# A change to a kernel

A Trainium2 kernel in Tile. Each change is traced through the code before it is run; then its result is given, and at the end why.

## The inputs

From the reference program:

~~~python
D_MODEL = 1024
BATCH = 1
SEQ = 128
DEPTH = 2
DEC_BATCH = 1
DEC_SEQ = 512
PAST_LEN = 256
GRID_W = 64
N_MIXERS = 2
N_HYENA_LAYERS = (DEPTH + 1) // 2
N_ATTN_LAYERS = DEPTH // 2
N_HEADS = 8
N_KV_HEADS = 2
HEAD_DIM = 128
QKV_DIM = (N_HEADS + 2 * N_KV_HEADS) * HEAD_DIM
Q_BLOCK = 128
ROPE_THETA = 10000.0
QK_EPS = 1e-6
HYENA_ORDER = 2
POS_EMB_DIM = 33
FILTER_WIDTH = 64
N_INNER_MLPS = 2
FAST_DECAY_PCT = 0.3
SLOW_DECAY_PCT = 1.5
DECAY_TARGET = 1e-2
MOD_SHIFT = 0.0
D_FF = 2816
LN_EPS = 1e-5
N_MOD = 6
DN_ALPHA = (2 * DEPTH) ** 0.25
DN_BETA = (8 * DEPTH) ** -0.25
kernel_name = 'hybrid_hyena_gqa_diffusion_step'
F32 = jnp.float32
~~~

The reference program's inputs, by name, type and shape:

~~~text
x_prompt: float32 [1, 128, 1024]
x_sample: float32 [1, 512, 1024]
cache_k: float32 [1, 1, 256, 2, 128]
cache_v: float32 [1, 1, 256, 2, 128]
c: float32 [1, 1024]
c_ctx: float32 [1024]
w_mod: float32 [2, 1024, 6144]
b_mod: float32 [2, 6144]
ln_g: float32 [2, 2, 1024]
ln_b: float32 [2, 2, 1024]
hy_in_w: float32 [1, 1024, 3072]
hy_in_b: float32 [1, 3072]
hy_short_w: float32 [1, 3, 3072]
hy_short_b: float32 [1, 3072]
hy_pos_w1: float32 [1, 33, 64]
hy_pos_b1: float32 [1, 64]
hy_pos_w2: float32 [1, 2, 64, 64]
hy_pos_b2: float32 [1, 2, 64]
hy_pos_wout: float32 [1, 64, 2048]
hy_freq: float32 [1, 64]
hy_filt_bias: float32 [1, 1024]
hy_out_w: float32 [1, 1024, 1024]
hy_out_b: float32 [1, 1024]
at_qkv_w: float32 [1, 1024, 1536]
at_qkv_b: float32 [1, 1536]
at_q_gain: float32 [1, 128]
at_k_gain: float32 [1, 128]
at_o_w: float32 [1, 1024, 1024]
at_o_b: float32 [1, 1024]
ff_in_w: float32 [2, 1024, 5632]
ff_in_b: float32 [2, 5632]
ff_conv_w: float32 [2, 3, 5632]
ff_conv_b: float32 [2, 5632]
ff_out_w: float32 [2, 2816, 1024]
ff_out_b: float32 [2, 1024]
~~~

## The kernel

This version passes the check below. Parts that the changes do not touch are left out, as marked.

~~~python
import math
from contextlib import ExitStack
import numpy as np
import concourse.bacc as bacc
import concourse.bass as bass
import concourse.tile as tile
from concourse import bass_utils, mybir
from concourse.masks import make_identity
F32 = mybir.dt.float32
F32R = mybir.dt.float32r
AF = mybir.ActivationFunctionType
ALU = mybir.AluOpType
AX = mybir.AxisListType
P = 128
D = 1024
KD = D // P
L = 512
LC = 128
NT = L + LC
FF = 2816
KF = FF // P
WC = 644
WO = 642
C0 = 514
ALPHA = 4.0 ** 0.25
# ... lines 26 to 33 left out
LAT3 = (0, 1, 2)
REST = (3, 4)
ALL5 = (0, 1, 2, 3, 4)
def shape_constants():
    f4 = np.float32
    def pos(n):
# ... lines 40 to 44 left out
        lo, hi = math.log(1e-2) / 1.5, math.log(1e-2) / 0.3
# ... lines 46 to 71 left out
    cols = np.tile(np.arange(64), L // 64).astype(f4)
# ... lines 73 to 81 left out
def laid_out(x):
    def col(a):
        return a.reshape(-1, P).T
    def dup(a):
        return np.concatenate([a, a]).reshape(P, 1)
    parts = [("c", col(x["c"])), ("cc", col(x["c_ctx"])), ("bm0", col(x["b_mod"][0])), ("bm1", col(x["b_mod"][1])),
# ... lines 88 to 95 stand in the diff
    for k, a in parts:
        COLS[k] = (n, n + a.shape[1])
        n += a.shape[1]
    out = {"cols": np.concatenate([a for _, a in parts], 1)}
    fm = np.zeros((P, 4, P), np.float32)
    w1, w2 = x["hy_pos_w1"][0], x["hy_pos_w2"][0]
    for r in range(2):
        fm[64 * r:64 * r + 33, 0, 64 * r:64 * r + 64] = w1
        fm[64 * r:64 * r + 64, 1, 64 * r:64 * r + 64] = w2[0]
        fm[64 * r:64 * r + 64, 2 + r, :] = np.concatenate([w2[1], w2[1]], 1)
# ... lines 106 to 111 stand in the diff
    out["xr"] = xt
    out["w_mod"] = x["w_mod"]
    out["hy_in"] = x["hy_in_w"][0].reshape(KD, P, 12, 256).transpose(2, 1, 0, 3)
    out["ff_in"] = x["ff_in_w"].reshape(2, KD, P, KF, 256).transpose(0, 3, 2, 1, 4)
    out["hy_out"] = x["hy_out_w"][0].reshape(KD, P, D).transpose(1, 0, 2)
    out["at_o"] = x["at_o_w"][0].reshape(KD, P, D).transpose(1, 0, 2)
    out["ff_out"] = x["ff_out_w"].reshape(2, KF, P, 2, 512).transpose(0, 3, 2, 1, 4)
    out["qkv"] = x["at_qkv_w"][0].reshape(KD, P, 3, 512).transpose(2, 1, 0, 3)
    out["qkv_b"] = x["at_qkv_b"]
    g = [x["at_k_gain"][0], x["at_q_gain"][0]]
    out["gains"] = np.concatenate([np.stack([a, a.reshape(64, 2)[:, ::-1].reshape(P)]) for a in g]).reshape(1, 4 * P)
    out["ck"] = x["cache_k"][0, 0].transpose(2, 1, 0)
    out["cv"] = x["cache_v"][0, 0].reshape(2, P, 256).transpose(1, 0, 2)
# ... lines 125 to 130 stand in the diff
        self.n = 0
        self.cst = self.pool(ctx, "cst")
        self.wp = self.pool(ctx, "wp")
        self.sp = self.pool(ctx, "sp")
        self.open_psum()
        self.dram = ctx.enter_context(tc.tile_pool(name="dram", bufs=1, space=bass.MemoryType.DRAM))
    def uid(self, s):
        self.n += 1
        return f"{s}_{self.n}"
    def pool(self, stack, name, side=None, bufs=1, space=None):
        kw = {"space": space} if space else {}
        return stack.enter_context(self.tc.tile_pool(name=name, bufs=bufs, side=side, reuse_waits="tile", **kw))
    def open_psum(self):
        self.psum_stack = ExitStack()
        self.p1 = self.pool(self.psum_stack, "p1", bufs=8, space=bass.MemoryType.PSUM)
    def ps1(self):
        return self.p1.tile([P, 512], F32, tag="p1", name=self.uid("p1"))
    def raw(self, shape):
        return self.wp.tile(shape, F32, tag="raw", name=self.uid("raw"), bufs=3)
# ... lines 150 to 156 stand in the diff
        self.nc.scalar.copy(out=hi, in_=full)
        (lo_eng or self.nc.vector).tensor_tensor(out=lo, in0=full, in1=hi.bitcast(F32), op=ALU.subtract)
    def mm3(self, out, sh, sl, mh, ml, start, stop):
        mm = self.nc.tensor.matmul
        mm(out, lhsT=sh, rhs=mh, start=start, stop=False)
        mm(out, lhsT=sh, rhs=ml, start=False, stop=False)
        mm(out, lhsT=sl, rhs=mh, start=False, stop=stop)
    def vec(self, name):
        a, b = COLS[name]
        return self.cols[:, a:b]
    def setup(self):
        nc, io, cst = self.nc, self.io, self.cst
        self.cols = cst.tile([P, io["cols"].shape[1]], F32, name="cols")
# ... lines 170 to 189 left out
    def ln_g(self, l, j):
        return self.vec("ln_g")[:, (2 * l + j) * 8:(2 * l + j + 1) * 8]
    def ln_b(self, l, j):
        return self.vec("ln_b")[:, (2 * l + j) * 8:(2 * l + j + 1) * 8]
# ... lines 194 to 197 left out
    def mods_units(self, l, rounds):
        nc = self.nc
        for r in rounds:
            ps = None
            for k in range(KD):
                if ps is None:
                    ps = self.ps1()
                raw = self.raw([P, 2048])
                nc.sync.dma_start(out=raw, in_=self.io["w_mod"][l, k * P:(k + 1) * P, r * 2048:(r + 1) * 2048])
                for j in range(4):
                    nc.tensor.matmul(ps[32 * j:32 * j + 32, :], lhsT=self.condT[:, k, :],
                                     rhs=raw[:, j * 512:(j + 1) * 512], start=(k == 0), stop=(k == KD - 1),
                                     skip_group_check=True, tile_position=(0, 32 * j))
                if k == KD - 1:
                    sb = self.small([P, 512])
                    nc.scalar.copy(out=sb, in_=ps)
                    pt = self.ps1()
                    for q in range(4):
                        nc.tensor.transpose(out=pt[:, q * P:(q + 1) * P], in_=sb[:, q * P:(q + 1) * P], identity=self.ident)
                    v = pt.rearrange("p (q j i) -> p i j q", q=4, i=32)
                    for i in range(2):
                        nc.vector.tensor_tensor(
                            out=self.modsT[l][:, i, r * 16:(r + 1) * 16].rearrange("p (j q) -> p j q", q=4),
                            in0=v[:, i], in1=self.vec(f"bm{l}")[:, r * 16:(r + 1) * 16].rearrange("p (j q) -> p j q", q=4),
                            op=ALU.add)
                yield
    def to_dram_rows(self, vecs, n, name):
        nc = self.nc
        ps = self.ps1()
# ... lines 227 to 232 left out
    def derive(self, l):
        nc = self.nc
        v = self.cst.tile([P, 9, 8], F32, tag="derv", name=f"derv{l}", bufs=1)
        tmp = self.cst.tile([P, 8], F32, tag="dtmp", name=f"dtmp{l}", bufs=1)
        for i in range(2):
            nc.vector.tensor_copy(out=v[:, i, :], in_=self.mod(l, i, 2))
            nc.vector.tensor_copy(out=v[:, 2 + i, :], in_=self.mod(l, i, 5))
        nc.vector.tensor_scalar_mul(v[:, 4, :], self.ln_g(l, 0), ALPHA)
        for i in range(2):
            nc.vector.tensor_tensor(out=tmp, in0=self.mod(l, i, 5), in1=self.out_b(l, 1), op=ALU.mult)
            nc.vector.scalar_tensor_tensor(out=v[:, 5 + i, :], in0=self.ln_b(l, 0), scalar=ALPHA, in1=tmp,
                                           op0=ALU.mult, op1=ALU.add)
            if l == 0:
                nc.vector.tensor_tensor(out=v[:, 7 + i, :], in0=self.mod(0, i, 2), in1=self.out_b(0, 0), op=ALU.mult)
        n = 9 if l == 0 else 7
        self.dv = getattr(self, "dv", {})
        self.dv[l] = self.to_dram_rows(v[:, 0:n, :], n, f"dv{l}")
    def derive_next(self):
# ... lines 251 to 258 left out
        self.dn = self.to_dram_rows(v, 3, "dn")
    def h_scalars(self, g, b, l, shift, scale, name):
        nc = self.nc
        a = self.cst.tile([P, 2, 8], F32, name=name + "a")
        s = self.cst.tile([P, 2, 8], F32, name=name + "b")
        for i in range(2):
            nc.vector.tensor_tensor(out=a[:, i], in0=self.mod(l, i, scale), in1=g, op=ALU.mult)
# ... lines 266 to 277 stand in the diff
            return h[0], h[1], slice(i * P, (i + 1) * P)
        return h[2], h[3], slice((i - 3) * P, (i - 2) * P)
    def make_h(self, x, i, h, a, b):
        nc = self.nc
        hh, hl, cs = self.h_part(h, i)
# ... lines 283 to 296 left out
    def rstd(self, var, out, n, eps_col):
# ... lines 298 to 301 left out
        nc.scalar.activation(sd, ve, AF.Sqrt)
        nc.vector.reciprocal(out=out, in_=sd)
        nc.vector.tensor_tensor(out=sd, in0=out, in1=out, op=ALU.mult)
# ... lines 305 to 316 stand in the diff
        for n in range(2):
            nc.vector.bn_stats(out=st[:, n, :], in_=x[:, n * 512:(n + 1) * 512])
        mv = self.tiny([P, 2], "mv")
        nc.vector.bn_aggr(out=mv, in_=st)
# ... lines 321 to 325 left out
    def fm_load(self, w):
        raw = self.raw([P, KD, 256])
        self.nc.sync.dma_start(out=raw, in_=w)
        return raw
    def fm_weights(self, raw, half):
        wh = self.whl([P, KD, P])
        wl = self.whl([P, KD, P])
        self.split(raw[:, :, half * P:(half + 1) * P], wh, wl, self.nc.gpsimd)
        return wh, wl
    def fm_chunk(self, ws, hh, hl, n):
        ps = self.ps1()
        for k in range(KD):
            self.mm3(ps[:, :n], ws[0][:, k], ws[1][:, k], hh[:, k], hl[:, k], k == 0, k == KD - 1)
        return ps
    def fm_tile(self, raw, half, h):
        ws = self.fm_weights(raw, half)
# ... lines 342 to 354 stand in the diff
        bias = vec[:, o:o + 1]
        for dst, src in ((zs[:, 1:385], ps[0][:, 0:384]), (zs[:, 385:513], ps[1][:, 0:128]), (zs[:, 515:643], ps[1][:, 128:256])):
# ... lines 357 to 432 stand in the diff
        a = self.small([P, n])
        for i, w in enumerate(parts):
            ps = self.ps1()
            nc.tensor.matmul(ps[:, 0:320], lhsT=w, rhs=rhs, start=True, stop=True)
            nc.vector.tensor_scalar(out=a[:, 320 * i:320 * i + 320], in0=ps[:, 0:320], scalar1=b, scalar2=freq,
                                    op0=ALU.add, op1=ALU.mult)
        t = self.small([P, n])
# ... lines 440 to 447 left out
    def filter_mlp(self, fp):
        nc, io = self.nc, self.io
# ... lines 450 to 463 left out
    def filter_consts(self, fp):
        nc, io = self.nc, self.io
# ... lines 466 to 473 left out
    def filter_weights(self, fp, g):
        nc, io = self.nc, self.io
        raw = fp.tile([P, 2, 256], F32, tag="wor", name=f"wor{g}", bufs=2)
# ... lines 477 to 488 left out
    def filter_group(self, fp, g, kst, ws):
        nc = self.nc
        sh, sl, dec, fb = ws
        th, tl, tctx = [], [], None
        for t in (4, 0, 1, 2, 3):
# ... lines 494 to 497 left out
            kt = fp.tile([P, 2, 256], F32, tag="kt", name=f"kt{g}_{t}", bufs=3)
# ... lines 499 to 513 left out
        kst[g] = d
        def piece(j):
            return fp.tile([P, 512], F32, tag="K", name=f"K{g}_{j}", bufs=3)
        for part in range(2):
# ... lines 518 to 533 left out
        for part in range(2):
# ... lines 535 to 538 left out
    def first_h(self, h):
        nc = self.nc
        a, b = self.modsT[0][:, :, 8:16], self.modsT[0][:, :, 0:8]
        for k0 in range(0, KD, 3):
            m = min(3, KD - k0)
            raw = self.raw([P, m, NT])
            nc.sync.dma_start(out=raw, in_=self.io["xt"][:, k0:k0 + m])
            for j in range(m):
                k = k0 + j
                full = self.small([P, NT])
                for i, cs in ((0, slice(0, L)), (1, slice(L, NT))):
                    nc.vector.tensor_scalar(out=full[:, cs], in0=raw[:, j, cs], scalar1=a[:, i, k:k + 1],
# ... lines 551 to 557 stand in the diff
            ch = hy.tile([P, 2, 2, 256], F32R, name=f"dft{nm}h")
            cl = hy.tile([P, 2, 2, 256], F32R, name=f"dft{nm}l")
            for m in range(2):
                t = self.small([P, 2, 256])
                nc.sync.dma_start(out=t, in_=io[key][:, m])
                self.split(t, ch[:, m], cl[:, m])
# ... lines 564 to 573 left out
        def conv(part, g, half, ps=None):
# ... lines 575 to 577 left out
            return self.conv_tile(ps, self.vec("hv"), part * 8 + 2 * g + half, 24)
        class Group:
            pass
        def begin(g):
            q = Group()
            q.eo, q.uc = {}, {}
            q.K = hy.tile([P, 5, 512], F32, tag="K", name=f"Kr{g}")
# ... lines 585 to 591 stand in the diff
            nc.vector.tensor_tensor(out=uc, in0=t1[:, C0:WO], in1=tv[:, C0:WO], op=ALU.mult)
            eo = hy.tile([P, 2, 256], F32, tag="eo", name=self.uid("eo"), bufs=2)
            nc.vector.tensor_tensor(out=eo[:, 0], in0=u[:, 0], in1=u[:, 1], op=ALU.add)
# ... lines 595 to 614 left out
        def spectrum(g, q):
            eh, el, ec = q.e
            K = q.K
            zh = hy.tile([P, 4, 2, 256], F32R, tag="zh", name=self.uid("zh"))
            zl = hy.tile([P, 4, 2, 256], F32R, tag="zl", name=self.uid("zl"))
            def dft(out, m, b0):
                for f in range(2):
                    fs = slice(f * P, (f + 1) * P)
                    for t in range(2):
# ... lines 624 to 631 stand in the diff
                self.split(m1, zh[:, o].rearrange("p f c -> p (f c)"), zl[:, o].rearrange("p f c -> p (f c)"))
            pa = [self.ps1(), self.ps1()]
            dft(pa[0], 0, 0)
            dft(pa[1], 1, 2)
            product(0, 0, pa[0], 2, pa[1], ALU.add)
            product(3, 0, pa[1], 2, pa[0], ALU.subtract)
            pb = [self.ps1(), self.ps1()]
            dft(pb[0], 0, 2)
            dft(pb[1], 1, 0)
            product(2, 1, pb[0], 3, pb[1], ALU.add)
            product(1, 1, pb[1], 3, pb[0], ALU.subtract)
            pc = self.ps1()
# ... lines 644 to 651 stand in the diff
            nc.vector.tensor_tensor(out=m1[:, 1], in0=pc[:, 0:256], in1=ki, op=ALU.mult)
            nc.vector.tensor_tensor(out=m2[:, 1], in0=pc[:, 256:512], in1=kr, op=ALU.mult)
            nc.vector.tensor_tensor(out=yc[:, 0], in0=m1[:, 0], in1=m2[:, 0], op=ALU.add)
            nc.vector.tensor_tensor(out=yc[:, 1], in0=m1[:, 1], in1=m2[:, 1], op=ALU.subtract)
            return zh, zl, yc
        def inverse(g, z, x0s):
            zh, zl, yc = z
            for half in range(2):
                ct = 2 * g + half
                cs = slice(half * P, (half + 1) * P)
                ps, pc = self.ps1(), self.ps1()
                for dst, z0 in ((0, 0), (1, 2)):
                    out = ps[:, dst * 256:(dst + 1) * 256]
                    for m in range(2):
                        for f in range(2):
                            self.mm3(out, zh[:, z0 + m, f, cs], zl[:, z0 + m, f, cs], ih[:, m, f], il[:, m, f],
# ... lines 668 to 676 stand in the diff
                nc.vector.tensor_tensor(out=xy[:, ct, 0:512:2], in0=ye[:, 0], in1=x0[:, 0:512:2], op=ALU.mult)
                nc.vector.tensor_tensor(out=xy[:, ct, 511:0:-2], in0=ye[:, 1], in1=x0[:, 511:0:-2], op=ALU.mult)
                nc.vector.tensor_tensor(out=xy[:, ct, 512:640], in0=pc[:, 0:LC], in1=x0[:, C0:WO], op=ALU.mult)
# ... lines 680 to 685 stand in the diff
                first = [None] * 3
            t1 = conv(1, g, 0, first[0])
            tv = conv(2, g, 0, first[1])
            gated(q, 0, t1, tv)
# ... lines 690 to 692 left out
            turn(q, 0)
            tv = conv(2, g, 1)
            gated(q, 1, t1, tv)
# ... lines 696 to 709 stand in the diff
            got = self.fm_tiles(parts[:3], h, pending) if j == 0 else []
            for half in range(2):
                o = j + half
# ... lines 713 to 722 stand in the diff
    def attention(self, h, hstack, ap, oT, outs, pending, after):
        nc, io, tc = self.nc, self.io, self.tc
        kTh = ap.tile([P, 2, 768], F32R, name="kTh")
# ... lines 726 to 731 left out
        st = ExitStack()
        rp = self.pool(st, "rope")
        qb = rp.tile([P, 1536], F32, name="qkvb")
# ... lines 735 to 741 stand in the diff
            nc.sync.dma_start(out=g.rearrange("p a d -> p (a d)"), in_=io["gains"].broadcast_to([P, 4 * P]))
            for t, nm in enumerate(("k", "q")):
                ta = rp.tile([P, 4, P], F32, name=f"{nm}ta")
                tb = rp.tile([P, 4, P], F32, name=f"{nm}tb")
                nc.gpsimd.tensor_tensor(out=ta, in0=cs, in1=g[:, 2 * t:2 * t + 1].broadcast_to([P, 4, P]), op=ALU.mult)
                nc.gpsimd.tensor_tensor(out=tb, in0=sn, in1=g[:, 2 * t + 1:2 * t + 2].broadcast_to([P, 4, P]), op=ALU.mult)
                gains.append(g[:, 2 * t:2 * t + 1])
                tabs.append((ta, tb))
        def caches():
# ... lines 751 to 756 left out
        def act(k, toks):
            r = {}
            for i in toks:
                hh, hl, c = self.h_part(h, i)
                r[i] = (hh[:, k, c], hl[:, k, c])
            return r
        zb = {}
        def biased(c0):
            def done(i, ps):
                z = self.small([P, 4, P])
                nc.vector.tensor_tensor(out=z.rearrange("p h d -> p (h d)"), in0=ps[0], in1=qb[:, c0:c0 + 512], op=ALU.add)
# ... lines 768 to 774 stand in the diff
            nc.vector.tensor_scalar_mul(ss[:, 0:nh], ss[:, 0:nh], 1.0 / P)
            rs = self.tiny([P, nh, 1], f"rs{nh}")
            self.rstd(ss[:, 0:nh], rs.rearrange("p h o -> p (h o)"), nh, 1)
            nc.vector.tensor_tensor(out=z, in0=z, in1=rs.broadcast_to([P, nh, P]), op=ALU.mult)
            if i == 4:
                nc.vector.tensor_tensor(out=z, in0=z, in1=gains[isk].broadcast_to([P, nh, P]), op=ALU.mult)
# ... lines 781 to 793 left out
        def kv_norm(i):
# ... lines 795 to 804 left out
        def kv_turn(i):
# ... lines 806 to 810 left out
        def q_norm(n, i):
            normed(zb[n * 512, i], 4, i, 1)
        def q_turn(n, i):
            v = turn_heads(zb.pop((n * 512, i)), 4)
            nc.scalar.copy(out=qT[:, 4 * n:4 * n + 4, i * P:(i + 1) * P], in_=v)
        def plan(*items):
            d = {}
            for k, f, *a in items:
                d.setdefault(k, []).append(lambda f=f, a=a: f(*a))
# ... lines 820 to 834 stand in the diff
            pp = self.pool(st2, "pp", side="right", bufs=2)
            sp2 = self.pool(st2, "sp2", bufs=2, space=bass.MemoryType.PSUM)
            self.p1 = self.pool(st2, "spt", bufs=4, space=bass.MemoryType.PSUM)
            def context_scores(grp):
                ps = self.ps1().rearrange("p (h t) -> p h t", h=4)
                pr = pp.tile([P, 4, P], F32, tag="pc", name=self.uid("pc"), bufs=1)
# ... lines 841 to 854 left out
            def context_values(grp):
                po = self.ps1()
                nc.tensor.matmul(po, lhsT=vc[:, grp * P:(grp + 1) * P], rhs=zb["t", grp], start=True, stop=True)
                nc.scalar.copy(out=oT[:, 4 * grp:4 * grp + 4, 512:640], in_=po.rearrange("p (h t) -> p h t", h=4))
            heads = {}
# ... lines 860 to 866 stand in the diff
                s = sp2.tile([P, 2, 512], F32, tag="s", name=self.uid("s"))
                for j in range(2):
                    ks = slice(j * 384, (j + 1) * 384)
                    self.mm3(s[:, j, 0:384], qh[:, qs], ql[:, qs], kTh[:, hd // 4, ks], kTl[:, hd // 4, ks], True, True)
                pr = pp.tile([P, 2, 384], F32, tag="pr", name=self.uid("pr"), bufs=3)
# ... lines 872 to 878 left out
            def turned(u, pr, ph, pl):
                for b in range(2):
# ... lines 881 to 884 left out
                    cs = slice((u % 2) * P, (u % 2 + 1) * P)
                    self.split(v, ph[:, 3 * b:3 * b + 3, cs], pl[:, 3 * b:3 * b + 3, cs])
            def values(u, ph, pl):
                hd, qh = u // 4, (u % 4) // 2
# ... lines 889 to 897 left out
            late = None
            for u in range(32):
# ... lines 900 to 907 left out
                if late:
                    values(*late)
                    late = None
                if u % 2 == 1:
                    late = (u, ph, pl)
            values(*late)
        self.open_psum()
    def run(self, outs):
        nc, tc, io = self.nc, self.tc, self.io
        self.setup()
        hstack, xyst, hyst = (ExitStack() for _ in range(3))
        h = self.open_h(hstack)
        kst = {}
        with ExitStack() as st:
# ... lines 922 to 927 left out
            ws = self.filter_weights(fp, 0)
            for _ in m0:
                pass
            for g in range(4):
                nxt = self.filter_weights(fp, g + 1) if g < 3 else None
                self.filter_group(fp, g, kst, ws)
                ws = nxt
                if g == 1:
                    self.first_h(h)
# ... lines 937 to 954 stand in the diff
        with ExitStack() as st:
            gp = self.pool(st, "gbp", side="right")
            gb = [gp.tile([P, D], F32, name=f"gb{i}") for i in range(2)]
            for i in range(2):
# ... lines 959 to 986 stand in the diff
                self.derive_next()
            act = self.act_split(lambda k: hid[:, k], {0: 0, 1: P, 2: 2 * P, 3: 3 * P, 4: C0})
# ... lines 989 to 995 stand in the diff
                y2 = env["bc"].tile([P, D], F32, name="lnb")
                nc.sync.dma_start(out=y2, in_=io["ln_b"].broadcast_to([P, D]))
                def final(i, x):
# ... lines 999 to 1005 stand in the diff
            if l == 1:
                break
            ast = ExitStack()
# ... lines 1009 to 1019 stand in the diff
_OUTS = [(LC, D), (L, D), (LC, 256), (LC, 256)]
def kernel(**inputs):
# ... lines 1022 to 1025 left out
    io = {n[3:]: nc.dram_tensor(n, a.shape, mybir.dt.from_np(a.dtype), kind="ExternalInput").ap() for n, a in arrays.items()}
    outs = [nc.dram_tensor(f"out_{i}", s, F32, kind="ExternalOutput").ap() for i, s in enumerate(_OUTS)]
# ... lines 1028 to 1033 left out
~~~

## The check

Each version is built for the chip and then run in the instruction-level simulator with its race detector on. The run must end, and the outputs must be finite and agree with the reference within bounds. A version can fail by a data race, a semaphore race, a deadlock, NaN or inf, wrong values, a read of memory that it has not written, or a refusal by the build. The simulator fills memory that was never written with NaN and refuses most reads of bytes that still belong to an earlier tile. Tile gives a tile its slot at its first write; tiles of one tag take their slots in the order in which the code first writes them, while other ready work may be reordered; a deadlock over slots is found when the kernel is built.

## Change 1, to the kernel above

~~~diff
--- before.py
+++ after.py
@@ -88,8 +88,6 @@
              ("hv", np.concatenate([col(x["hy_in_b"]), col(x["hy_short_w"]), col(x["hy_short_b"])], 1)),
              ("ln_g", col(x["ln_g"])), ("ln_b", col(x["ln_b"])),
              ("hob", col(x["hy_out_b"])), ("aob", col(x["at_o_b"])), ("fob", col(x["ff_out_b"]))]
-    for l in range(2):
-        parts.append((f"fv{l}", np.concatenate([col(x["ff_in_b"][l]), col(x["ff_conv_w"][l]), col(x["ff_conv_b"][l])], 1)))
     parts += [("fb0", dup(x["hy_pos_b1"][0])), ("fb1", dup(x["hy_pos_b2"][0, 0])), ("fb2", dup(x["hy_pos_b2"][0, 1])),
               ("freq", dup(x["hy_freq"][0]))]
     n = 0
@@ -106,6 +104,8 @@
     out["fmat"] = fm
     wo = x["hy_pos_wout"][0].reshape(64, 2, 4, 256).transpose(0, 2, 1, 3)
     out["wout"] = np.concatenate([wo, wo], 0)
+    out["fv"] = np.stack([np.concatenate([col(x["ff_in_b"][l]), col(x["ff_conv_w"][l]), col(x["ff_conv_b"][l])], 1)
+                          for l in range(2)])
     out["filt_bias"] = x["hy_filt_bias"]
     xt = np.concatenate([x["x_sample"][0], x["x_prompt"][0]], 0)
     out["xt"] = xt.T.reshape(KD, P, NT).transpose(1, 0, 2)
@@ -125,6 +125,46 @@
     out["ln_g"] = x["ln_g"][1, 1].reshape(1, D)
     out["ln_b"] = x["ln_b"][1, 1].reshape(1, D)
     return out
+class TokenPass:
+    def __init__(self, b, act, kt, w, nn, toks, lo_eng):
+        self.b, self.act, self.kt, self.w, self.nn, self.toks, self.lo_eng = b, act, kt, w, nn, toks, lo_eng
+        self.rk, self.wk = 4 // nn, 2 // nn
+        self.parts, self.ws = {}, {}
+        self.raw = None
+        self.next = 0
+    def prep(self, k):
+        b = self.b
+        while self.next <= min(k, self.kt - 1):
+            n = self.next
+            if n % self.rk == 0:
+                m = min(self.rk, self.kt - n)
+                self.raw = b.raw([P, m, self.nn * 512])
+                b.nc.sync.dma_start(out=self.raw, in_=self.w[:, n:n + m, :])
+            if n % self.wk == 0:
+                m = min(self.wk, self.kt - n)
+                self.cur = b.whl([P, m, self.nn * 512]), b.whl([P, m, self.nn * 512])
+                b.split(self.raw[:, n % self.rk:n % self.rk + m, :], *self.cur, self.lo_eng)
+            self.ws[n] = self.cur
+            self.parts[n] = self.act(n, self.toks)
+            self.next += 1
+    def run(self, done, hooks, follow=None, ahead=1):
+        b, kt, nn = self.b, self.kt, self.nn
+        outs = {(i, n): b.ps1() for i in self.toks for n in range(nn)}
+        for k in range(kt):
+            self.prep(k)
+            for f in hooks.get(k, ()):
+                f()
+            self.prep(k + ahead)
+            if follow and k + ahead >= kt:
+                follow.prep(k + ahead - kt)
+            parts, (wh, wl) = self.parts.pop(k), self.ws.pop(k)
+            for i in self.toks:
+                ah, al = parts[i]
+                for n in range(nn):
+                    cs = slice(n * 512, (n + 1) * 512)
+                    b.mm3(outs[i, n], ah, al, wh[:, k % self.wk, cs], wl[:, k % self.wk, cs], k == 0, k == kt - 1)
+        for i in self.toks:
+            done(i, [outs[i, n] for n in range(nn)])
 class Build:
     def __init__(self, ctx, tc, io):
         self.ctx, self.tc, self.nc, self.io = ctx, tc, tc.nc, io
@@ -150,7 +190,9 @@
     def whl(self, shape):
         return self.wp.tile(shape, F32R, tag="whl", name=self.uid("whl"), bufs=6)
     def small(self, shape, dt=F32):
-        return self.sp.tile(shape, dt, tag="small", name=self.uid("small"), bufs=7)
+        return self.sp.tile(shape, dt, tag="small", name=self.uid("small"), bufs=5)
+    def act_tile(self, shape, dt=F32R):
+        return self.sp.tile(shape, dt, tag="act", name=self.uid("act"), bufs=4)
     def tiny(self, shape, tag):
         return self.cst.tile(shape, F32, tag=tag, name=self.uid(tag), bufs=2)
     def split(self, full, hi, lo, lo_eng=None):
@@ -266,12 +308,15 @@
             nc.vector.tensor_tensor(out=s[:, i], in0=self.mod(l, i, scale), in1=b, op=ALU.mult)
             nc.vector.tensor_tensor(out=s[:, i], in0=s[:, i], in1=self.mod(l, i, shift), op=ALU.add)
         return a, s
-    def bcast(self, pool, dram_row):
-        t = pool.tile([P, D], F32, tag="bc", name=self.uid("bc"), bufs=3)
+    def bcast(self, pool, dram_row, bufs=3):
+        t = pool.tile([P, D], F32, tag="bc", name=self.uid("bc"), bufs=bufs)
         self.nc.sync.dma_start(out=t, in_=dram_row.broadcast_to([P, D]))
         return t
-    def open_h(self, stack):
+    def open_h(self, stack, ffn=None):
         hp = self.pool(stack, self.uid("hp"), side="right")
+        if ffn is not None:
+            self.fv = hp.tile([P, 220], F32, name=f"fv{ffn}")
+            self.nc.sync.dma_start(out=self.fv, in_=self.io["fv"][ffn])
         return tuple(hp.tile([P, KD, n], F32R, name=self.uid(s)) for s, n in (("hhA", 384), ("hlA", 384), ("hhB", 256), ("hlB", 256)))
     def h_part(self, h, i):
         if i < 3:
@@ -305,12 +350,12 @@
         nc.vector.tensor_tensor(out=sd, in0=sd, in1=ve, op=ALU.mult)
         nc.vector.tensor_scalar(out=sd, in0=sd, scalar1=-0.5, scalar2=1.5, op0=ALU.mult, op1=ALU.add)
         nc.vector.tensor_tensor(out=out, in0=out, in1=sd, op=ALU.mult)
-    def residual(self, ps, x, g, n):
+    def residual(self, ps, x, g, n, eng):
         nc = self.nc
         t = self.small([P, 512])
         cs = slice(n * 512, (n + 1) * 512)
         nc.vector.tensor_tensor(out=t, in0=ps, in1=g[:, cs], op=ALU.mult)
-        nc.gpsimd.tensor_tensor(out=x[:, cs], in0=x[:, cs], in1=t, op=ALU.add)
+        eng.tensor_tensor(out=x[:, cs], in0=x[:, cs], in1=t, op=ALU.add)
     def layer_norm(self, x):
         nc = self.nc
         st = self.tiny([P, 2, 6], "bnst")
@@ -342,13 +387,13 @@
         return self.fm_chunk(ws, h[0], h[1], 384), self.fm_chunk(ws, h[2], h[3], 256)
     def fm_tiles(self, parts, h, pending):
         ws, a = [], []
-        for p in parts:
+        for j, p in enumerate(parts):
             ws.append(self.fm_weights(*p))
             a.append(self.fm_chunk(ws[-1], h[0], h[1], 384))
-            if pending:
+            if j and pending:
                 pending.pop(0)()
         return [(x, self.fm_chunk(w, h[2], h[3], 256)) for x, w in zip(a, ws)]
-    def conv_tile(self, ps, vec, o, stride):
+    def conv_tile(self, ps, vec, o, stride, odd=False):
         nc = self.nc
         zs = self.zs[self.nz % 3]
         self.nz += 1
@@ -357,76 +402,57 @@
             nc.scalar.activation(dst, src, AF.Identity, bias=bias)
         w = [vec[:, stride * (1 + t) + o:stride * (1 + t) + o + 1] for t in range(3)]
         cb = vec[:, 4 * stride + o:4 * stride + o + 1]
-        t = self.small([P, WO])
+        t = self.act_tile([P, WO], F32) if odd else self.small([P, WO])
         nc.gpsimd.tensor_scalar(out=t, in0=zs[:, 1:1 + WO], scalar1=w[1], scalar2=cb, op0=ALU.mult, op1=ALU.add)
         nc.vector.scalar_tensor_tensor(out=t, in0=zs[:, 0:WO], scalar=w[0], in1=t, op0=ALU.mult, op1=ALU.add)
         nc.vector.scalar_tensor_tensor(out=t, in0=zs[:, 2:2 + WO], scalar=w[2], in1=t, op0=ALU.mult, op1=ALU.add)
         return t
-    def tm_pass(self, act, kt, w, nn, toks, done, lo_eng, hooks={}):
-        nc = self.nc
-        outs = {(i, n): self.ps1() for i in toks for n in range(nn)}
-        cols = nn * 512
-        rk, wk = 4 // nn, 2 // nn
-        raw = wh = wl = None
-        for k in range(kt):
-            for f in hooks.get(k, ()):
-                f()
-            if k % rk == 0:
-                m = min(rk, kt - k)
-                raw = self.raw([P, m, cols])
-                nc.sync.dma_start(out=raw, in_=w[:, k:k + m, :])
-            if k % wk == 0:
-                m = min(wk, kt - k)
-                wh = self.whl([P, m, cols])
-                wl = self.whl([P, m, cols])
-                self.split(raw[:, k % rk:k % rk + m, :], wh, wl, lo_eng)
-            parts = act(k, toks)
-            for i in toks:
-                ah, al = parts[i]
-                for n in range(nn):
-                    cs = slice(n * 512, (n + 1) * 512)
-                    self.mm3(outs[i, n], ah, al, wh[:, k % wk, cs], wl[:, k % wk, cs], k == 0, k == kt - 1)
-        for i in toks:
-            done(i, [outs[i, n] for n in range(nn)])
+    def tm_pass(self, act, kt, w, nn, toks, lo_eng):
+        return TokenPass(self, act, kt, w, nn, toks, lo_eng)
     def act_split(self, full, offs, eng=None):
         def act(k, toks):
             lo = offs[toks[0]]
             hi = offs[toks[-1]] + P
             src = full(k)[:, lo:hi]
-            th = self.small([P, hi - lo], F32R)
-            tl = self.small([P, hi - lo], F32R)
+            th = self.act_tile([P, hi - lo])
+            tl = self.act_tile([P, hi - lo])
             self.split(src, th, tl, eng if toks == LAT3 else None)
             return {i: (th[:, offs[i] - lo:offs[i] - lo + P], tl[:, offs[i] - lo:offs[i] - lo + P]) for i in toks}
         return act
-    def out_projection(self, act, kt, w, xs, gates, finish, hooks=None):
+    def out_passes(self, act, kt, w):
         v, g = self.nc.vector, self.nc.gpsimd
-        def half0(i, ps):
-            self.residual(ps[0], xs[i], gates()[1 if i == 4 else 0], 0)
-        def done(i, ps):
+        if kt == KD:
+            return [self.tm_pass(act, kt, w, 2, LAT3, v), self.tm_pass(act, kt, w, 2, REST, v)]
+        return [self.tm_pass(act, kt, w[0], 1, ALL5, v), self.tm_pass(act, kt, w[1], 1, LAT3, v),
+                self.tm_pass(act, kt, w[1], 1, REST, g)]
+    def out_projection(self, passes, xs, gates, finish, hooks=None):
+        def done(i, ps, n0=None):
             for n, p in enumerate(ps):
-                self.residual(p, xs[i], gates()[1 if i == 4 else 0], n + 2 - len(ps))
-        if kt == KD:
-            wl, nn, at, e1 = w, 2, (0, 2, 4, 6), g
+                self.residual(p, xs[i], gates()[1 if i == 4 else 0], n if n0 is None else n0,
+                              self.nc.vector if i in REST else self.nc.gpsimd)
+        if len(passes) == 2:
+            last, at = done, (0, 2, 4, 6)
         else:
-            wl, nn, at, e1 = w[1], 1, (0, 5, 10, 15), v
-            self.tm_pass(act, kt, w[0], 1, ALL5, half0, v)
-        self.tm_pass(act, kt, wl, nn, LAT3, done, e1, hooks or {})
+            def last(i, ps):
+                done(i, ps, 1)
+            at = (0, 5, 10, 15)
+            passes[0].run(done, {}, passes[1])
+        passes[-2].run(last, hooks or {}, passes[-1])
         steps = {k: [] for k in at}
         for i in range(3):
             steps[at[i]].append(lambda i=i: self.layer_norm(xs[i]))
             steps[at[i + 1]].append(lambda i=i: finish(i, xs[i]))
-        self.tm_pass(act, kt, wl, nn, REST, done, g, steps)
+        passes[-1].run(last, steps)
         for i in REST:
             self.layer_norm(xs[i])
         return [lambda i=i: finish(i, xs[i]) for i in REST]
-    def carry(self, bst, xs, row):
-        nc = self.nc
-        bc = self.pool(bst, self.uid("vb"))
-        v1 = self.bcast(bc, row(0))
-        v2 = [self.bcast(bc, row(1 + i)) for i in range(2)]
-        for i, x in enumerate(xs):
-            nc.gpsimd.tensor_tensor(out=x, in0=x, in1=v1, op=ALU.mult)
-            nc.gpsimd.tensor_tensor(out=x, in0=x, in1=v2[1 if i == 4 else 0], op=ALU.add)
+    def carry(self, xs, row):
+        with ExitStack() as st:
+            bc = self.pool(st, self.uid("vb"))
+            for r, op, part in ((0, ALU.mult, xs), (1, ALU.add, xs[:4]), (2, ALU.add, xs[4:])):
+                t = self.bcast(bc, row(r), 1)
+                for x in part:
+                    self.nc.gpsimd.tensor_tensor(out=x, in0=x, in1=t, op=op)
     def sin_layer(self, parts, rhs, b, freq):
         nc = self.nc
         n = len(parts) * 320
@@ -551,7 +577,7 @@
                                             scalar2=b[:, i, k:k + 1], op0=ALU.mult, op1=ALU.add)
                 self.split(full[:, 0:384], h[0][:, k], h[1][:, k])
                 self.split(full[:, 384:640], h[2][:, k], h[3][:, k], nc.gpsimd if k % 2 else None)
-    def hyena(self, h, xy, fill, kst, hy):
+    def hyena(self, h, xy, fill, kst, hy, ready, before):
         nc, io = self.nc, self.io
         cons = {}
         for nm, key in (("f", "k_fwd"), ("i", "k_inv")):
@@ -585,7 +611,7 @@
             nc.sync.dma_start(out=q.K, in_=kst[g])
             return q
         def gated(q, half, t1, tv):
-            u = self.small([P, 2, 256])
+            u = self.act_tile([P, 2, 256], F32)
             nc.vector.tensor_tensor(out=u[:, 0], in0=t1[:, 0:512:2], in1=tv[:, 0:512:2], op=ALU.mult)
             nc.vector.tensor_tensor(out=u[:, 1], in0=t1[:, 511:0:-2], in1=tv[:, 511:0:-2], op=ALU.mult)
             uc = hy.tile([P, P], F32, tag="uc", name=self.uid("uc"), bufs=2)
@@ -624,8 +650,8 @@
                         self.mm3(out[:, f * 256:(f + 1) * 256], fh[:, m, t, fs], fl[:, m, t, fs],
                                  eh[:, b0 + t], el[:, b0 + t], t == 0, t == 1)
             def product(o, ka, a, kb, b, op):
-                m1 = hy.tile([P, 512], F32, tag="m", name=self.uid("m"), bufs=3)
-                m2 = hy.tile([P, 512], F32, tag="m", name=self.uid("m"), bufs=3)
+                m1 = self.small([P, 512])
+                m2 = self.small([P, 512])
                 nc.vector.tensor_tensor(out=m1, in0=a, in1=K[:, ka], op=ALU.mult)
                 nc.vector.tensor_tensor(out=m2, in0=b, in1=K[:, kb], op=ALU.mult)
                 nc.vector.tensor_tensor(out=m1, in0=m1, in1=m2, op=op)
@@ -644,8 +670,8 @@
             for m in range(2):
                 nc.tensor.matmul(pc[:, m * 256:(m + 1) * 256], lhsT=cd[:, m], rhs=ec, start=True, stop=True)
             yc = hy.tile([P, 2, 256], F32, tag="yc", name=self.uid("yc"))
-            m1 = hy.tile([P, 2, 256], F32, tag="m", name=self.uid("m"), bufs=3)
-            m2 = hy.tile([P, 2, 256], F32, tag="m", name=self.uid("m"), bufs=3)
+            m1 = self.small([P, 2, 256])
+            m2 = self.small([P, 2, 256])
             kr, ki = K[:, 4, 0:256], K[:, 4, 256:512]
             nc.vector.tensor_tensor(out=m1[:, 0], in0=pc[:, 0:256], in1=kr, op=ALU.mult)
             nc.vector.tensor_tensor(out=m2[:, 0], in0=pc[:, 256:512], in1=ki, op=ALU.mult)
@@ -668,9 +694,9 @@
                                      m == 0 and f == 0, m == 1 and f == 1)
                 for m in range(2):
                     nc.tensor.matmul(pc[:, 0:LC], lhsT=yc[:, m, cs], rhs=cd[:, 2 + m], start=(m == 0), stop=(m == 1))
-                T = self.small([P, 256])
+                T = self.act_tile([P, 256], F32)
                 nc.scalar.copy(out=T, in_=ps[:, 256:512])
-                ye = self.small([P, 2, 256])
+                ye = self.act_tile([P, 2, 256], F32)
                 nc.vector.tensor_tensor(out=ye[:, 0], in0=ps[:, 0:256], in1=T, op=ALU.add)
                 nc.vector.tensor_tensor(out=ye[:, 1], in0=ps[:, 0:256], in1=T, op=ALU.subtract)
                 x0 = x0s[half]
@@ -680,6 +706,10 @@
         z, x0s = {}, {}
         for g in range(4):
             q = begin(g)
+            if g == 3:
+                for _ in fill:
+                    pass
+                ready()
             if g == 0:
                 first = self.fm_tiles([tile_of(1, 0, 0), tile_of(2, 0, 0), tile_of(1, 0, 1)], h, [])
             else:
@@ -696,14 +726,16 @@
             x0s[g] = [conv(0, g, 0)]
             turn(q, 1)
             x0s[g].append(conv(0, g, 1))
+            if g == 3:
+                before()
             z[g] = spectrum(g, q)
-        for _ in fill:
-            pass
         return lambda: inverse(3, z[3], x0s[3])
-    def ffn_in(self, l, h, hid, fill, pending):
+    def ffn_in(self, l, h, hid, fill, pending, late):
         nc = self.nc
         w = self.io["ff_in"][l]
         for j in range(0, KF, 2):
+            if j == 4:
+                late()
             rg = self.fm_load(w[j // 2])
             rv = self.fm_load(w[11 + j // 2])
             parts = [(rg, 0), (rv, 0), (rg, 1), (rv, 1)]
@@ -713,10 +745,10 @@
                 pg, pv = (got[2 * half + t] if 2 * half + t < len(got) else None for t in range(2))
                 pg = pg or self.fm_tile(rg, half, h)
                 next(fill, None)
-                tg = self.conv_tile(pg, self.vec(f"fv{l}"), o, 44)
+                tg = self.conv_tile(pg, self.fv, o, 44)
                 nc.scalar.activation(tg, tg, AF.Gelu_apprx_tanh)
                 pv = pv or self.fm_tile(rv, half, h)
-                tv = self.conv_tile(pv, self.vec(f"fv{l}"), 22 + o, 44)
+                tv = self.conv_tile(pv, self.fv, 22 + o, 44, True)
                 nc.vector.tensor_tensor(out=hid[:, o, :], in0=tg, in1=tv, op=ALU.mult)
         for _ in fill:
             pass
@@ -735,7 +767,7 @@
         gains, tabs = [], []
         def prepare():
             nc.sync.dma_start(out=qb, in_=io["qkv_b"].broadcast_to([P, 1536]))
-            cs, sn = self.small([P, 4, P]), self.small([P, 4, P])
+            cs, sn = self.act_tile([P, 4, P], F32), self.act_tile([P, 4, P], F32)
             nc.sync.dma_start(out=cs, in_=io["k_rope"][:, 0])
             nc.sync.dma_start(out=sn, in_=io["k_rope"][:, 1])
             g = rp.tile([P, 4, P], F32, name="gains")
@@ -768,7 +800,7 @@
                 zb[c0, i] = z
             return done
         def normed(z, nh, i, isk):
-            sq = self.small([P, nh, P])
+            sq = self.act_tile([P, nh, P], F32)
             ss = self.tiny([P, 4], "ss")
             for j in range(nh):
                 nc.scalar.activation(sq[:, j], z[:, j], AF.Square, accum_out=ss[:, j:j + 1])
@@ -820,15 +852,12 @@
             return d
         w = io["qkv"]
         v = nc.vector
-        self.tm_pass(act, KD, w[2], 1, LAT3, biased(1024), v,
-                     plan((2, pending[0]), (3, prepare), (4, pending[1]), (6, caches)))
-        self.tm_pass(act, KD, w[2], 1, REST, biased(1024), v,
-                     plan((0, kv_norm, 0), (2, kv_norm, 1), (3, kv_turn, 0), (4, kv_norm, 2), (6, kv_turn, 1)))
-        self.tm_pass(act, KD, w[0], 1, ALL5, biased(0), v,
-                     plan((0, kv_norm, 3), (1, kv_turn, 2), (1, kv_norm, 4), (2, kv_turn, 3), (3, kv_turn, 4)))
-        self.tm_pass(act, KD, w[1], 1, ALL5, biased(512), v,
-                     plan((0, q_norm, 0, 0), (1, q_norm, 0, 1), (2, q_turn, 0, 0), (2, q_norm, 0, 2), (3, q_turn, 0, 1),
-                          (3, q_norm, 0, 3), (4, q_turn, 0, 2), (4, q_norm, 0, 4), (5, q_turn, 0, 3), (6, q_turn, 0, 4)))
+        ps = [self.tm_pass(act, KD, w[c], 1, toks, v) for c, toks in ((2, LAT3), (2, REST), (0, ALL5), (1, ALL5))]
+        ps[0].run(biased(1024), plan((2, pending[0]), (3, prepare), (4, pending[1]), (6, caches)), ps[1])
+        ps[1].run(biased(1024), plan((0, kv_norm, 0), (2, kv_norm, 1), (3, kv_turn, 0), (4, kv_norm, 2), (6, kv_turn, 1)), ps[2])
+        ps[2].run(biased(0), plan((0, kv_norm, 3), (1, kv_turn, 2), (1, kv_norm, 4), (2, kv_turn, 3), (3, kv_turn, 4)), ps[3])
+        ps[3].run(biased(512), plan((0, q_norm, 0, 0), (1, q_norm, 0, 1), (2, q_turn, 0, 0), (2, q_norm, 0, 2), (3, q_turn, 0, 1),
+                                    (3, q_norm, 0, 3), (4, q_turn, 0, 2), (4, q_norm, 0, 4), (5, q_turn, 0, 3), (6, q_turn, 0, 4)))
         hstack.close()
         self.psum_stack.close()
         with ExitStack() as st2:
@@ -860,7 +889,7 @@
             def scores(u):
                 hd, qb = divmod(u, 4)
                 if qb == 0:
-                    heads[hd] = [pp.tile([P, 512], F32R, tag=t, name=self.uid(t)) for t in ("qh", "ql")]
+                    heads[hd] = [self.act_tile([P, 512]) for _ in range(2)]
                     self.split(qT[:, hd, 0:512], *heads[hd])
                 qh, ql = heads[hd]
                 qs = slice(qb * P, (qb + 1) * P)
@@ -937,18 +966,19 @@
         xyp = self.pool(xyst, "xyp")
         xy = xyp.tile([P, KD, NT], F32, name="xy")
         hy = self.pool(hyst, "hy")
-        last = self.hyena(h, xy, self.mods_units(0, (1, 2)), kst, hy)
+        act = self.act_split(lambda k: xy[:, k], {i: i * P for i in range(5)})
+        passes = self.out_passes(act, KD, io["hy_out"])
+        last = self.hyena(h, xy, self.mods_units(0, (1, 2)), kst, hy, lambda: self.derive(0), lambda: passes[0].prep(1))
         hstack.close()
-        self.derive(0)
         xp = self.pool(self.ctx, "xp", side="right")
         xs = [xp.tile([P, D], F32, name=f"x{i}") for i in range(5)]
         hstack, bst = ExitStack(), ExitStack()
         env = {}
-        def open_ln(dram, row, fields):
+        def open_ln(dram, row, fields, ffn=None):
             env["bc"] = self.pool(bst, self.uid("bc"))
-            env["gates"] = [self.bcast(env["bc"], dram[row + i:row + i + 1, :]) for i in range(2)]
+            env["gates"] = [self.bcast(env["bc"], dram[row + i:row + i + 1, :], 2 if fields else 3) for i in range(2)]
             if fields:
-                env["h"] = self.open_h(hstack)
+                env["h"] = self.open_h(hstack, ffn)
                 env["a"], env["b"] = self.h_scalars(*fields)
         def finish(i, x):
             self.make_h(x, i, env["h"], env["a"], env["b"])
@@ -959,28 +989,22 @@
                 nc.sync.dma_start(out=gb[i], in_=self.dv[0][7 + i:8 + i, :].broadcast_to([P, D]))
             for i in range(5):
                 nc.sync.dma_start(out=xs[i], in_=io["xr"][i * P:(i + 1) * P, :])
-                nc.gpsimd.tensor_scalar(out=xs[i], in0=xs[i], scalar1=ALPHA, scalar2=0.0, op0=ALU.mult, op1=ALU.add)
-                nc.gpsimd.tensor_tensor(out=xs[i], in0=xs[i], in1=gb[1 if i == 4 else 0], op=ALU.add)
+                nc.vector.scalar_tensor_tensor(out=xs[i], in0=xs[i], scalar=ALPHA, in1=gb[1 if i == 4 else 0],
+                                               op0=ALU.mult, op1=ALU.add)
         def hook():
             last()
             hyst.close()
-            open_ln(self.dv[0], 0, (self.ln_g(0, 0), self.ln_b(0, 0), 0, 3, 4, "s01"))
-        act = self.act_split(lambda k: xy[:, k], {i: i * P for i in range(5)}, nc.gpsimd)
-        pending = self.out_projection(act, KD, io["hy_out"], xs, lambda: env["gates"], finish, {6: [hook]})
+            open_ln(self.dv[0], 0, (self.ln_g(0, 0), self.ln_b(0, 0), 0, 3, 4, "s01"), 0)
+        pending = self.out_projection(passes, xs, lambda: env["gates"], finish, {5: [hook]})
         bst.close()
         xyst.close()
-        def then_carry(pending, row):
-            def both(f=pending[-1]):
-                f()
-                st = ExitStack()
-                self.carry(st, xs, row)
-                st.close()
-            return pending[:-1] + [both]
-        pending = then_carry(pending, lambda i: self.dv[0][4 + i:5 + i, :])
+        def carry(d):
+            return lambda: self.carry(xs, lambda i: d[i:i + 1, :])
+        late = carry(self.dv[0][4:7])
         for l in range(2):
             hst = ExitStack()
             hid = self.pool(hst, f"hid{l}").tile([P, KF, WO], F32, name=f"hid{l}")
-            self.ffn_in(l, env["h"], hid, self.mods_units(1, (0, 1, 2)) if l == 0 else iter(()), pending)
+            self.ffn_in(l, env["h"], hid, self.mods_units(1, (0, 1, 2)) if l == 0 else iter(()), pending, late)
             hstack.close()
             if l == 0:
                 self.derive(1)
@@ -989,7 +1013,7 @@
             w = io["ff_out"][l]
             if l == 0:
                 open_ln(self.dv[0], 2, (self.ln_g(0, 1), self.ln_b(0, 1), 1, 0, 1, "s10"))
-                pending = self.out_projection(act, KF, w, xs, lambda: env["gates"], finish)
+                pending = self.out_projection(self.out_passes(act, KF, w), xs, lambda: env["gates"], finish)
             else:
                 open_ln(self.dv[1], 2, None)
                 y1 = self.bcast(env["bc"], io["ln_g"])
@@ -999,7 +1023,7 @@
                     nc.vector.tensor_tensor(out=x, in0=x, in1=y1, op=ALU.mult)
                     nc.vector.tensor_tensor(out=x, in0=x, in1=y2, op=ALU.add)
                     nc.sync.dma_start(out=outs[0] if i == 4 else outs[1][i * P:(i + 1) * P, :], in_=x)
-                for f in self.out_projection(act, KF, w, xs, lambda: env["gates"], final):
+                for f in self.out_projection(self.out_passes(act, KF, w), xs, lambda: env["gates"], final):
                     f()
             bst.close()
             hst.close()
@@ -1009,11 +1033,11 @@
             oT = self.pool(ast, "oTp").tile([P, 8, NT], F32, name="oT")
             with ExitStack() as st:
                 self.attention(env["h"], hstack, self.pool(st, "ap"), oT, outs, pending,
-                               lambda: then_carry([lambda: None], lambda i: self.dn[i:i + 1, :])[0]())
-            open_ln(self.dv[1], 0, (self.ln_g(1, 0), self.ln_b(1, 0), 1, 3, 4, "s11"))
+                               carry(self.dn))
+            open_ln(self.dv[1], 0, (self.ln_g(1, 0), self.ln_b(1, 0), 1, 3, 4, "s11"), 1)
             act = self.act_split(lambda k: oT[:, k], {i: i * P for i in range(5)})
-            pending = self.out_projection(act, KD, io["at_o"], xs, lambda: env["gates"], finish)
-            pending = then_carry(pending, lambda i: self.dv[1][4 + i:5 + i, :])
+            pending = self.out_projection(self.out_passes(act, KD, io["at_o"]), xs, lambda: env["gates"], finish)
+            late = carry(self.dv[1][4:7])
             bst.close()
             ast.close()
         self.psum_stack.close()
~~~

### Trace

1. The diff in order.
 - `laid_out`: the `fv0`/`fv1` columns leave `cols`; a new input `fv` holds the same arrays.
 - `TokenPass`: replaces `tm_pass`, with `prep` running one k ahead and `follow` preparing the next pass (tags `raw`, `whl`).
 - `small` goes from 7 to 5 slots; new tag `act` has 4.
 - `bcast` gets `bufs`; `open_h` may load `self.fv`; `residual` takes an engine.
 - `fm_tiles` pops `pending` only from j=1; `conv_tile` may write to `act`.
 - `out_passes`/`out_projection` are recast; `carry` uses one `bc` slot.
 - `hyena`: `ready` and `before` at g=3, with u, T and ye in `act` and m1/m2 in `small`.
 - `ffn_in` calls `late` at j=4; attention moves cs, sn, sq, qh and ql to `act`.
 - `run`: new hook at k=5, fused residual start, delayed carries.

2. `fv`: does the new name carry the same bytes at the same indices? `ff_in_b[l]` has 5632 values, so 44 columns. `conv_tile` reads taps at 44, 88 and 132 and the bias at 176, giving 220 columns, which matches `hp.tile([P, 220])`. The DMA from `io["fv"][ffn]` is issued in `open_h` before any read. `open_ln` passes 0 for s01, nothing for s10 and 1 for s11, so each `ffn_in` meets its own layer's tile, and `hstack` closes after `ffn_in`. The index mapping is intact.

3. `TokenPass` indices, nn=2, kt=8: rk=2, wk=1. `prep(1)` loads one raw [P,2,1024] and makes two whl pairs, 4 of 6 slots. At k=4, `prep(5)`; at k=7, `prep(8)` is clamped by `kt - 1` and `follow.prep(0)` runs. For nn=1, kt=22: rk=4, wk=2; the last raw begins at n=20 with m=2, and the last pair covers 20 and 21. At k=21 that pair and the follower's first pair make 4 whl tiles. For its `whl` slots a split for a later k waits on matmuls of earlier k, which TensorE runs in program order as the Trainium skill's TensorE page states; no circular wait forms.

4. `act` slots in projections: `act_split` takes two per k. Parts k and k+1 fill all 4. Can `prep(k+2)` hang? It comes after the matmuls of k in the code, and those release two slots. With `follow`, parts 21 and follower 0 are also 4; follower 1 is prepared only in the next `run`, after the matmuls of 21. ALL5 spans 0 to 514+128 = 642 columns, 2568 bytes. This closes.

5. Early preparation at g=3: `before()` reads xy[:, 0] and xy[:, 1]. These are ct 0 and 1, written by `inverse(0)`. Only `inverse(3)` is returned, so earlier inverses run inside the loop; their call is in left-out lines 690 to 692. z[0] exists from the end of g=0, and xy reads are tracked dependencies. All four `act` slots then hold parts 0 and 1 while `spectrum(3)` runs; it takes only hy tiles, `small` and PSUM. No cycle there.

6. Hook at k=5: `last()` writes xy columns 6 and 7. Is either read earlier? At k=4 `prep(5)` is the furthest; `prep(6)` follows the hooks of k=5. `inverse(3)` needs T and ye in `act`: parts 5 hold two, parts 4 are released after their matmuls, so T and ye fit and the second half reuses them once VectorE is done. PSUM: 3 tokens by 2 halves are 6 banks, plus ps and pc makes 8 of 8; the second half waits for the first half's evacuation, which depends on nothing later. The order holds at the tightest point.

7. `small` in hyena with 5 slots: x0s of the previous group hold 2, t1 and tv take 2, so 4. In `spectrum`, two x0 plus m1 and m2 make 4; m1 and m2 die in each product. At g=3, `fill` and `derive(0)` run with two x0 held, leaving three. `derive(0)` needs mods rounds 1 and 2, and the exhausted `fill` has written both. The free slots suffice.

8. `small` in attention: z tiles live from `biased` to the turn. Pass 0 leaves 3; in pass 1 z0 and z1 are turned; its end adds z3 and z4, so 3. Pass 2's hooks turn those, then its end writes five z tiles, 5 of 5. At pass 3, `q_norm` 0 runs before any `q_turn`. Does it need another `small`? `sq` now comes from `act`; the printed part of `normed` asks `small` for nothing more. Lines 781 to 793 are left out, so a rotary temporary cannot be excluded; `sq` is available as one. After pass 3 the five q tiles of half 1 replace five already popped by k=6. Where `zb["t", grp]` is allocated is also left out. No printed line creates a sixth live tile, but this is the thinnest margin.

9. `act` in attention: cs and sn die after ta/tb; the local `act` only slices h. `heads` needs two tiles per head, four slots cover two heads, and an interleaved `sq` waits only for finished tiles.

10. `fm_tiles` and `pending`: with three parts, pops occur at j=1 and j=2, so finish(3) and finish(4) both precede the 256-column chunks that read h[2], h[3]. The list has two entries.

11. `carry`: does it alter xs before finish reads it? `late()` runs at j=4, after both pops, and before the out-projection. Row 0 multiplies all, row 1 is added to xs[:4], row 2 to xs[4:], equal to the old arithmetic. `dv[0][4:7]`, `dn` and `dv[1][4:7]` exist when the lambda is made. One `bc` slot is refilled after its readers release it. Pool `vb` opens above `hid` and closes at once, in stack order.

12. Operands: GpSimd touches only SBUF in `residual` and `carry`; VectorE reads PSUM ps as the single PSUM input, as the PSUM page of the Trainium skill requires. For 22-step passes, `done` gets n=0 for pass 0, and `last` passes n0=1. For two-bank passes n runs 0 and 1. With fields, `bc` has 2 slots for 2 gates; without, 3 for gates plus y1. Both are enough.

13. Space: two extra slots net add about 5.1 KiB, while `cols` loses 1760 bytes, hy loses 6 KiB, pp loses the head tiles, and `vb`/`bc` shrink. A total cannot be formed because fp and ap are partly left out.

14. Weighing: no printed line reads early or forms a cycle. The riskiest new access is the early xy split; hooks preceding `prep(k + ahead)` close it at k=5. Residual doubt lies in the five `small` slots filled by five z tiles, which the move of `sq` to `act` appears to meet. The forecast is a pass.

Verdict before the run: it passes the check (chance of passing: 69 in 100).

### Result

The version passed the check.

## Why change 1 passed

A near version deadlocked:

~~~text
DeadlockException: Deadlock detected!
Tile small_1225_8875 (needed by I-8877, InstActivation from kernel.py::799) is waiting for a slot of tag 'small' of pool 'sp' (bufs=5); all of that tag's slots are held by small_1215_8860, small_1216_8862, small_1217_8864, small_1218_8866, small_1219_8868.
Tile raw_1621_10852 (needed by I-10853, InstDMACopy from kernel.py::142) is waiting for a slot of tag 'raw' of pool 'wp' (bufs=3); all of that tag's slots are held by raw_1594_10690, raw_1603_10744, raw_1612_10798.
[cut]
~~~

From that version to this one (the hunks that bear on the fault; 11 others are left out):

~~~diff
--- before.py
+++ after.py
@@ -794,5 +801,5 @@
             return done
         def normed(z, nh, i, isk):
-            sq = self.small([P, nh, P])
+            sq = self.act_tile([P, nh, P], F32)
             ss = self.tiny([P, 4], "ss")
             for j in range(nh):
~~~

The tightest place is the `small` tag, cut from seven slots to five. `biased` allocates one z per token with `self.small([P, 4, P])`, and `zb` keeps it until its turn. Pass `ps[2]` covers `ALL5`, so five z tiles fill all five slots. In `ps[3]` the plan runs `(0, q_norm, 0, 0)` before any `q_turn`, and only `q_turn` pops one of these tiles.

`normed` needs a scratch tile at that moment. This version writes `sq = self.act_tile([P, nh, P], F32)`, which draws on the four `act` slots. The attention's own `act` only slices `h`, so it takes none of them.

The near version has `sq = self.small([P, nh, P])`. Its message says `small_1225_8875`, needed by an `InstActivation`, waits while five `small` tiles hold all of `bufs=5`. That fits the `AF.Square` that first writes `sq`; the holders are likely the five z tiles, since the message does not name the pass. The norm would wait for a slot that only the later turn frees. The `raw` line is likely a consequence.

The rule comes from the message: a first write needs a free slot of its tag. In the kernel before the change, `bufs=7` left two slots beyond the five z tiles.

On a chip. No chip run of this version is shown, and a pass in the simulator leaves that open.

The trace in hindsight. Step 8 decided it: it counted five z tiles in five slots at the end of `ps[2]`, saw `q_norm` run before any `q_turn`, and named the move of `sq` to `act`. Step 14 kept that as the remaining doubt.



The run settles the doubt left in step 8 about a rotary temporary and `zb["t", grp]`, both in left-out lines: neither caused a deadlock here. It also settles the space total that step 13 could not form, and the call of the earlier `inverse` that step 5 took from left-out lines.

To carry over. When a change cuts the slots of a shared tag, count the tiles kept across a pass boundary and check whether the first hook of the next pass needs one more of that tag before any hook frees one.
